# A change to a kernel

A Trainium2 kernel in raw Bass. Each change is traced through the code before it is run; then its result is given, and at the end why.

## The inputs

From the reference program:

~~~python
D_MODEL = 1024
BATCH = 1
SEQ = 256
DEPTH = 2
BRANCH_WIDTH = 512
N_BRANCHES = 3
SWA_Q_HEADS = 8
SWA_KV_HEADS = 2
SWA_GROUP = SWA_Q_HEADS // SWA_KV_HEADS
SWA_HEAD_DIM = BRANCH_WIDTH // SWA_Q_HEADS
WINDOW = 128
N_BUCKETS = 32
MAX_DISTANCE = 128
CONV_CHANNELS = BRANCH_WIDTH
CONV_WIDTH = 31
MLA_HEADS = 8
MLA_Q_RANK = 256
MLA_KV_RANK = 128
MLA_NOPE_DIM = 64
MLA_ROPE_DIM = 32
MLA_V_DIM = BRANCH_WIDTH // MLA_HEADS
ROPE_THETA = 10000.0
Q_BLOCK = 128
D_FF = 4 * D_MODEL
EPS = 1e-6
NEG_INF = -1e30
IN_SPLIT_SIZES = (
    SWA_Q_HEADS * SWA_HEAD_DIM,
    SWA_KV_HEADS * SWA_HEAD_DIM,
    SWA_KV_HEADS * SWA_HEAD_DIM,
    2 * CONV_CHANNELS,
    MLA_Q_RANK,
    MLA_KV_RANK,
    MLA_ROPE_DIM,
    N_BRANCHES * D_MODEL,
)
IN_COLS = sum(IN_SPLIT_SIZES)
IN_SPLIT_POINTS = tuple(sum(IN_SPLIT_SIZES[: i + 1]) for i in range(len(IN_SPLIT_SIZES) - 1))
DEPTH_2 = 1
GRID_W = 64
CTX_LEN = 256
H_RET = 4
RET_DK = 128
RET_DV = 128
RET_W = H_RET * RET_DV
def setup_inputs(seed=0):
    out = dict(first_inputs(seed))
    for name, value in second_inputs(seed + 1).items():
        if name != "x":
            out[name + "_2"] = value
    return out
def setup_inputs(seed=0):
    import zlib
    import numpy as np
    out = dict(_drawn_inputs(seed))
    spreads = {}
    factors = {'swa_sinks': 5.902,
     'g_q_norm': 4.025,
     'g_kv_norm': 3.303,
     'b_conv_ln': 3.579,
     'norm_mix_post_2': 4.203,
     'norm_ffn_post_2': 6.246,
     'gdn_a_log_2': 2.812,
     'ret_gn_w_2': 4.008,
     'gdn_norm_w_2': 4.677}
    for name, (base, spread) in spreads.items():
        noise = np.random.default_rng([zlib.crc32(name.encode()), seed]).standard_normal(out[name].shape)
        drawn = base * np.exp(spread * noise) if base else spread * noise
        out[name] = jnp.asarray(drawn.astype(out[name].dtype))
    for name, factor in factors.items():
        out[name] = (out[name] * factor).astype(out[name].dtype)
    return out
~~~

## The kernel

This version passes the check below. Parts that the changes do not touch are left out, as marked.

~~~python
from contextlib import ExitStack
import numpy as np
import concourse.bass as bass
import concourse.mybir as mybir
ALU = mybir.AluOpType
ACT = mybir.ActivationFunctionType
AX = mybir.AxisListType
F32 = mybir.dt.float32
I32 = mybir.dt.int32
F32R = mybir.dt.float32r
P = 128
D = 1024
T = 256
# ... lines 14 to 27 left out
RH = 4
C = 128
# ... lines 30 to 140 left out
def build(nc, stream, experts, params_once, params_layer, consts, positions, ctx_t, x_t, small, wt_rows, out):
    with ExitStack() as ctx:
# ... lines 143 to 303 left out
        MOD_FIRST = 4
# ... lines 305 to 326 left out
        def copy_bias_tile(act, i):
            act.wait_ge(s_bf, i + 1)
            nc.scalar.copy(bias_tile(i), ps[:, 2 + i, :]).then_inc(s_bc, 1)
# ... lines 330 to 348 left out
        vr = carve(6916, 4, RH, C)
        qr = carve(8964, 2, RH, C)
        qrT = carve(9988, RH, T)
# ... lines 352 to 361 left out
        ctxT = bias[:, :, :].rearrange("p h k -> p (h k)")[:, 0:KT * T].rearrange("p (k t) -> p k t", k=KT)
        sq_x = carve(23552, KT, T)
        sq2 = carve(12036, KT, 2 * T)
        bflat = bias[:, :, :].rearrange("p h k -> p (h k)")
        kr = bflat[:, 0:2048].rearrange("p (t h d) -> p t h d", t=4, h=RH)
        o_ret = bflat[:, 2048:3072].rearrange("p (t h d) -> p t h d", t=2, h=RH)
        o_gdn = qr
        stat2 = carve(11012, 2 * T)
        buf = [[carve(12036 + 3072 * d + 512 * n, RH, C) for n in range(6)] for d in range(2)]
        AT, MT, X, XT, U, PT = range(6)
# ... lines 372 to 377 left out
        r_qs = [carve(14596, RH, T), carve(15620, RH, T)]
        r_dm = carve(16644, RH, C)
        r_tmp = hT[:, 0:4, 0:C]
# ... lines 381 to 387 left out
        EARLY = [("rg", n) for n in range(4)] + [("gz", n) for n in range(4)] + [("ga", n) for n in range(4)]
        def early_home(n):
            nm, k = EARLY[n]
# ... lines 391 to 443 left out
        def C2(name, n=C, start=0):
            o = CP[name] - CP_FIRST + start
            return c2[:, o:o + n]
        la = sm[:, 0:32].rearrange("p (t c) -> p t c", t=4)
# ... lines 448 to 465 left out
        ksc = sm[:, 336:340]
        tmp_b = sm[:, 340:372].rearrange("p (t c) -> p t c", t=4)
        STEPS = [(q, s) for q in range(2) for s in range(2)]
# ... lines 469 to 475 stand in the diff
        F2 += ["gcol", "rkv100", "rkv101", "oret2", "oret3"]
        for q, s in STEPS:
            for d in range(2):
                F2 += [f"Gr{q}{s}{d}"]
            for d in range(2):
                F2 += [f"KK{q}{s}{d}", f"Br{q}{s}{d}"]
# ... lines 482 to 492 stand in the diff
                    F2 += ([f"XU{n}_{q}{s}{d}"] if n < 3 else []) + [f"UX{n}_{q}{s}{d}"]
            F2 += [f"w{q}{s}{d}" for d in range(2)] + [f"v{q}{s}{d}" for d in range(2)]
            if q:
                F2 += [f"Gq{q}{s}{d}" for d in range(2)] + [f"o{q}{s}{d}" for d in range(2)]
            F2 += [f"S{q}{s}{d}" for d in range(2)] + [f"early{3 * i + 2}"]
        F2 += [f"ga{i}" for i in range(2, 6)] + ["ryT0", "ryT1", "gyT0", "gyT1", "ga6", "ga7"]
        F2 += [f"wr{i}" for i in range(4)] + [f"wg{i}" for i in range(4)] + [f"wo{i}" for i in range(4)] + ["mnorm", "fnorm"]
        F2_AT = {name: n for n, name in enumerate(F2)}
        assert len(F2_AT) == len(F2)
        full2 = [sem(f"result_full_{b}") for b in range(8)]
        free2 = [sem(f"result_free_{b}") for b in range(8)]
        events = {name: sem(name) for name in (
            "squares", "modulated", "unit_squares", "heads_ready",
            "decay_ready", "ret_keys_scaled", "ret_scores", "ret_scores_decayed",
            "spread", "level_mask", "inverse", "u_copied", "rhs", "w_copied", "spread_q", "vnew", "queries", "tail", "heads_normed", "branch_inputs", "merged2",
# ... lines 508 to 511 left out
            "mean_squares", "roots", "x_steps", "normed", "copied", "pads_clear", "conv_inputs",
            "convs", "decay_exps",
            "ret_exps", "exponents",
# ... lines 515 to 545 left out
        def E_(name):
            return events[name]
        def b2(name):
            return F2_AT[name] % 8
        def bank2(name, *dims):
            v = ps[:, b2(name), :]
            return v if not dims else v.rearrange("p (a b) -> p a b", a=dims[0])
# ... lines 553 to 555 left out
        def got(eng, name):
            eng.wait_ge(full2[b2(name)], F2_AT[name] // 8 + 1)
        def read(eng, name):
            eng.sem_inc(free2[b2(name)], 1)
        def over(a, shape):
            return a.broadcast_to(shape)
        def heads_col(a, n=C):
            return a.rearrange("p (h o) -> p h o", o=1).broadcast_to([P, a.shape[1], n])
        def heads_row(a, h=RH):
            return a.rearrange("p (o n) -> p o n", o=1).broadcast_to([P, h, a.shape[1]])
        def second_tensor(pe):
# ... lines 567 to 589 left out
            def x_squares(src, first):
                def part(k):
                    pe.wait_ge(E_("squares"), first + k // 2)
                    return src[:, k, :]
                return part
            stats("fin", x_squares(sq_x, 1), KT, T)
            def mod_chunk(i):
                w = take().rearrange("p (f k n) -> p k f n", f=4, k=KT)
                room(pe, f"m{i}")
                for k in range(KT):
                    j = k % 4
                    mm = mul(bank2(f"m{i}", 4)[32 * j:32 * j + 32], csil_w[:, k, :], w[:, k], k < 4, k >= 4)
                done(mm, f"m{i}")
                spent()
# ... lines 604 to 609 left out
                        mm = nc.tensor.matmul(bank2(name)[:, o:o + 2], mod_row(i)[:, f * P:(f + 1) * P], lane[:, 0:2], start=True, stop=True)
                    mm.then_inc(E_("mod_turned"), 1)
                done(nc.tensor.matmul(bank2(name)[:, 64:66], mod_row(first + 3)[:, 0:P], lane[:, 0:2], start=True, stop=True), name)
            pe.wait_ge(E_("squares"), 5)
# ... lines 614 to 630 stand in the diff
                w = take()
                for h in range(4):
                    room(pe, f"{nm}{h}")
                    for k in range(KT):
                        mm = mul(bank2(f"{nm}{h}"), w[:, (h * KT + k) * P:(h * KT + k + 1) * P], hT[:, k, :], k == 0, k == KT - 1)
                    done(mm, f"{nm}{h}")
# ... lines 637 to 655 left out
            def keys_values(n):
# ... lines 657 to 660 left out
                for h in range(4):
                    mm = nc.tensor.matmul(bank2(name)[:, h * P:(h + 1) * P], r_ks[n % 2][:, h, :], vr[:, tile_of(q, s, d), h, :], start=True, stop=True)
                done(mm, name)
            xh = lambda k: hT[:, k, T:2 * T]
            token_tiles("rk", take(), range(4))
            spent()
            mod_chunk(4)
# ... lines 668 to 670 left out
            mod_chunk(5)
            features(["gqA", "gqB"], take(), xh, KT)
            spent()
            mod_chunk(6)
            conv_features("gv")
            mod_chunk(7)
# ... lines 677 to 688 left out
            mod_chunk(8)
# ... lines 690 to 692 left out
            for t in (2, 3):
                turned(f"qrT{t}", lambda h: qr[:, t - 2, h, :])
            mod_chunk(9)
# ... lines 696 to 698 left out
            mod_chunk(10)
            pe.wait_ge(E_("copied"), 4)
# ... lines 701 to 704 left out
            mod_chunk(11)
# ... lines 706 to 712 left out
            for t in range(4):
                for d, tri in enumerate(("tri_f", "tri_b")):
                    mm = nc.tensor.matmul(bank2("gcol")[:, 8 * t + 4 * d:8 * t + 4 * d + 4], C2(tri), la[:, t, 4 * d:4 * d + 4], start=True, stop=True)
            done(mm, "gcol")
# ... lines 717 to 733 stand in the diff
            def heads4(name, lhs, rhs, more=None):
                room(pe, name)
                for h in range(4):
                    y = bank2(name)[:, h * P:(h + 1) * P]
                    mm = nc.tensor.matmul(y, lhs(h), rhs(h), start=True, stop=more is None)
                    if more is not None:
                        mm = nc.tensor.matmul(y, more[0](h), more[1](h), start=False, stop=True)
                done(mm, name)
            early_chunk = [None]
            def early(n):
                if n % 4 == 0:
                    early_chunk[0] = take()
                name = f"early{n}"
                room(pe, name)
                for k in range(KT):
                    a = ((n % 4) * KT + k) * P
                    mm = mul(bank2(name)[:, 0:T], early_chunk[0][:, a:a + P], xh(k), k == 0, k == KT - 1)
                done(mm, name)
                if n % 4 == 3:
                    spent()
            for i, (q, s) in enumerate(STEPS):
# ... lines 755 to 772 stand in the diff
                        pe.wait_ge(E_("level_mask"), 2 * (4 * i + n) + d + 1)
                        if n:
# ... lines 775 to 781 stand in the diff
                        pe.wait_ge(E_("u_copied"), 2 * (3 * i + n - 1) + d + 1)
                        heads4(f"W0{n}_{q}{s}{d}", lambda h: B[U][:, h, :], lambda h: B[XT][:, h, :])
                    for d in range(2):
                        pe.wait_ge(E_("inverse"), inverse_at(i, n, 0, d))
                        heads4(f"W1{n}_{q}{s}{d}", lambda h: buf[d][U][:, h, :], lambda h: walk[d][:, h, :])
                    for d in range(2):
                        B = buf[d]
                        pe.wait_ge(E_("inverse"), inverse_at(i, n, 1, d))
                        if n < 3:
                            heads4(f"XU{n}_{q}{s}{d}", lambda h: walk[d][:, h, :], lambda h: B[U][:, h, :])
                        heads4(f"UX{n}_{q}{s}{d}", lambda h: B[U][:, h, :], lambda h: walk[d][:, h, :])
                for d in range(2):
                    B = buf[d]
                    pe.wait_ge(E_("rhs"), 2 * i + d + 1)
                    heads4(f"w{q}{s}{d}", lambda h: B[X][:, h, :], lambda h: B[XT][:, h, :])
                for d in range(2):
                    B = buf[d]
                    pe.wait_ge(E_("w_copied"), 2 * i + d + 1)
                    heads4(f"v{q}{s}{d}", lambda h: B[XT][:, h, :], lambda h: B[AT][:, h, :],
                           (lambda h: B[U][:, h, :], lambda h: state[d][:, h, :]))
                if q:
                    for d in range(2):
                        B = buf[d]
                        pe.wait_ge(E_("spread_q"), 2 * s + d + 1)
                        heads4(f"Gq{q}{s}{d}", lambda h: B[XT][:, h, :], lambda h: C2("tri_f" if d == 0 else "tri_b"))
                    for d in range(2):
                        B = buf[d]
                        pe.wait_ge(E_("vnew"), 2 * i + d + 1)
                        pe.wait_ge(E_("queries"), 2 * s + d + 1)
                        heads4(f"o{q}{s}{d}", lambda h: B[PT][:, h, :], lambda h: B[MT][:, h, :],
                               (lambda h: B[AT][:, h, :], lambda h: state[d][:, h, :]))
                for d in range(2):
                    B = buf[d]
                    pe.wait_ge(E_("vnew"), 2 * i + d + 1)
                    pe.wait_ge(E_("tail"), 2 * i + d + 1)
                    heads4(f"S{q}{s}{d}", lambda h: B[X][:, h, :], lambda h: B[MT][:, h, :])
                early(3 * i + 2)
# ... lines 819 to 821 left out
            for nm, src in (("ryT", o_ret), ("gyT", o_gdn)):
                pe.wait_ge(E_("heads_normed"), 1 if nm == "ryT" else 2)
                for t in range(2):
                    turned(f"{nm}{t}", lambda h: src[:, t, h, :])
# ... lines 826 to 836 left out
            def squares_part(first):
                def part(k):
                    pe.wait_ge(E_("squares"), first + k // 2)
# ... lines 840 to 846 left out
            for b in range(8):
                pe.wait_ge(free2[b], (len(F2) - b + 7) // 8)
            experts_tensor(pe)
        def experts_tensor(pe):
# ... lines 851 to 854 left out
                return gu[n % IN_RING][:, :].rearrange("p (m k c) -> p k m c", m=4, k=KT)[:, k]
            def weights_out(n, k, half):
                return dn[n % OUT_RING][:, :].rearrange("p (m k c) -> p k m c", m=8, k=2)[:, k, 4 * half:4 * half + 4]
            def wide(b, rows=slice(0, P)):
# ... lines 859 to 865 stand in the diff
            for t in range(2):
                for n in range(2):
                    for j in range(4):
                        z = nc.tensor.transpose(ps[:, ACC + 2 * t + n, j * P:(j + 1) * P], h2T[:, 4 * n + j, t * P:(t + 1) * P], T_("ident", P))
# ... lines 870 to 882 left out
            mm(ps[:, 3, 128:192], C2("strict_f"), sel[0], start=True, stop=True)
            mm(ps[:, 3, 192:256], ones_m, sel[0], start=True, stop=False)
            mm(ps[:, 3, 192:256], C2("strict_f"), sel[1], start=False, stop=True).then_inc(E_("tables_full"), 1)
            shared_in(1)
            pe.wait_ge(E_("routing"), 2)
            mm(ps[0:64, 2, 0:2], C2("strict_f")[0:64, 0:64], spare_n[0:64, :], start=True, stop=True).then_inc(E_("tables_full"), 1)
# ... lines 889 to 1000 left out
        def mod_row(i):
            if i < MOD_FIRST:
                return carve(24364 + 512 * i, 512)
            return (bflat[:, 2048:2560], bflat[:, 2560:3072], rope_cs[:, :, :].rearrange("p a t -> p (a t)"), T_("causal", 512))[i % 4]
        def second_scalar(act):
            link = Step(act, E_("scalar_step_2"))
            A = nc.scalar.activation
            for i in range(4):
                act.wait_ge(s_end, 4 * (LAYERS - 1) + i + 1)
                A(sq_x[:, 2 * i:2 * i + 2, :], xT[:, 2 * i:2 * i + 2, :], ACT.Square).then_inc(E_("squares"), 1)
# ... lines 1011 to 1014 left out
            def copy_mod(i):
                got(act, f"m{i}")
                if i >= 2 * MOD_FIRST:
                    act.wait_ge(E_("mod_turned"), i - MOD_FIRST + 1)
# ... lines 1019 to 1041 stand in the diff
                A(kdec[:, c:c + 1], C2("col", 1, 1 if c < 4 else 0), ACT.Exp, scale=lg)
                z = A(cdec[:, c:c + 1], lg, ACT.Exp, scale=float(C))
            z.then_inc(E_("ret_exps"), 1)
            for t in range(4):
                got(act, f"rk{t}")
                link(A(kr[:, t, :, :].rearrange("p h d -> p (h d)"), bank2(f"rk{t}"), ACT.Copy, scale=float(C ** -0.5)))
                read(act, f"rk{t}")
            act.sem_inc(E_("copied"), 1)
            copy_mod(4)
            for t in (2, 3):
                got(act, f"rq{t}")
                link(nc.scalar.copy(qr[:, t - 2, :, :].rearrange("p h d -> p (h d)"), bank2(f"rq{t}")))
                read(act, f"rq{t}")
            act.sem_inc(E_("copied"), 1)
            act.wait_ge(E_("pads_clear"), 1)
            def conv_input(name, dst, dims):
                got(act, name)
                nc.scalar.copy(dst, bank2(name, dims)).then_inc(E_("conv_inputs"), 1)
            def conv_read(name, n):
                act.wait_ge(E_("conv_inputs"), n)
                read(act, name)
# ... lines 1063 to 1065 left out
            copy_mod(5)
            for i, nm in enumerate(("gqA", "gqB")):
                conv_input(nm, gqpre[:, 2 * i:2 * i + 2, 1:T + 1], 2)
                conv_read(nm, 5 + i)
            copy_mod(6)
            for h in range(4):
                act.wait_ge(E_("convs"), h + 1)
                link(A(gkT[:, h, :], gkT[:, h, :], ACT.Silu))
                A(gkt[:, h, :, :].rearrange("p h d -> p (h d)"), gkT[:, h, :], ACT.Square).then_inc(E_("unit_squares"), 1)
# ... lines 1075 to 1077 left out
            for i in range(2):
                act.wait_ge(E_("convs"), 2 * i + 6)
                link(A(gqT[:, 2 * i:2 * i + 2, :], gqT[:, 2 * i:2 * i + 2, :], ACT.Silu))
                A(gvt[:, i, :, :].rearrange("p (a h) d -> p a (h d)", a=2), gqT[:, 2 * i:2 * i + 2, :], ACT.Square).then_inc(E_("unit_squares"), 1)
            copy_mod(7)
            got(act, "gab")
            link(nc.scalar.copy(ab, ps[:, b2("gab"), 0:64].rearrange("p (t c) -> p t c", t=4)))
            read(act, "gab")
            act.sem_inc(E_("copied"), 1)
# ... lines 1087 to 1104 left out
            act.sem_inc(E_("copied"), 1)
# ... lines 1106 to 1110 left out
            act.sem_inc(E_("decay_exps"), 1)
            copy_mod(8)
            for t in (2, 3):
                got(act, f"krT{t}")
                link(nc.scalar.copy(krT[:, :, (t - 2) * P:(t - 1) * P], bank2(f"krT{t}", 4)))
                read(act, f"krT{t}")
            for t in (2, 3):
                got(act, f"qrT{t}")
                link(nc.scalar.copy(qrT[:, :, (t - 2) * P:(t - 1) * P], bank2(f"qrT{t}", 4)))
                read(act, f"qrT{t}")
            act.sem_inc(E_("copied"), 1)
            copy_mod(9)
            for t in range(4):
                got(act, f"gkt{t}")
                link(nc.scalar.copy(gkt[:, t, :, :], bank2(f"gkt{t}", 4)))
                read(act, f"gkt{t}")
            copy_mod(10)
            act.wait_ge(E_("exponents"), 1)
            for c in range(8):
                lg = V_("ret_decay", c)
                for t in range(2):
                    z = A(r_qs[c // 4][:, c % 4, t * P:(t + 1) * P], rowb[c // 4], ACT.Exp, scale=lg)
            z.then_inc(E_("ret_exps"), 1)
            def copy_turned_values(t):
                got(act, f"gvt{t}")
                link(nc.scalar.copy(gvt[:, t, :, :], bank2(f"gvt{t}", 4)))
                read(act, f"gvt{t}")
            copy_turned_values(0)
            copy_turned_values(1)
            copy_mod(11)
            act.wait_ge(E_("exponents"), 2)
            for d in range(2):
                for h in range(4):
                    z = A((r_dm if d == 0 else r_tmp)[:, h, :], distm[d], ACT.Exp, scale=V_("ret_decay", 4 * d + h))
            z.then_inc(E_("ret_exps"), 1)
            copy_turned_values(2)
            copy_turned_values(3)
            act.sem_inc(E_("copied"), 1)
            act.wait_ge(E_("decay_ready"), 3)
            link(A(egcol, gcol, ACT.Exp))
            act.sem_inc(E_("decay_exps"), 1)
            def copy_early(n):
# ... lines 1153 to 1158 stand in the diff
                    B = buf[d]
                    act.wait_ge(E_("last"), 2 * i + d + 1)
                    A(eglast[d], glast[d], ACT.Exp)
                    link(A(etail[d], etail[d], ACT.Exp))
# ... lines 1163 to 1167 left out
                for n in range(1, 4):
                    for d in range(2):
                        got(act, f"U{n}_{q}{s}{d}")
                        link(nc.scalar.copy(buf[d][U], bank2(f"U{n}_{q}{s}{d}", 4)))
                        read(act, f"U{n}_{q}{s}{d}")
                        act.sem_inc(E_("u_copied"), 1)
                for d in range(2):
                    got(act, f"w{q}{s}{d}")
                    link(A(buf[d][U], bank2(f"w{q}{s}{d}", 4), ACT.Copy, scale=-1.0))
                    read(act, f"w{q}{s}{d}")
                    act.sem_inc(E_("w_copied"), 1)
                for d in range(2):
                    got(act, f"v{q}{s}{d}")
                    link(nc.scalar.copy(buf[d][MT], bank2(f"v{q}{s}{d}", 4)))
                    read(act, f"v{q}{s}{d}")
                    act.sem_inc(E_("vnew"), 1)
                if q:
                    for d in range(2):
                        got(act, f"Gq{q}{s}{d}")
                        link(A(buf[d][AT], bank2(f"Gq{q}{s}{d}", 4), ACT.Exp))
                        read(act, f"Gq{q}{s}{d}")
# ... lines 1189 to 1191 left out
            for i in range(2, 4):
                got(act, f"ga{i}")
                link(A(gates2(2 * i, 2), bank2(f"ga{i}", 2), ACT.Tanh, scale=0.5))
                read(act, f"ga{i}")
# ... lines 1196 to 1201 left out
            for i in range(4, 8):
                got(act, f"ga{i}")
                link(A(gates2(2 * i, 2), bank2(f"ga{i}", 2), ACT.Tanh, scale=0.5))
                read(act, f"ga{i}")
            act.sem_inc(E_("gates_ready_2"), 1)
            for i in range(4):
                got(act, f"wo{i}")
                A(sq_post[:, 2 * i:2 * i + 2, :], bank2(f"wo{i}", 2), ACT.Square, scale=0.5).then_inc(E_("squares"), 1)
            act.wait_ge(E_("mean_squares"), 12)
            A(stat3[:, 0:T], stat3[:, 0:T], ACT.Sqrt).then_inc(E_("roots"), 1)
            for i in range(4):
                act.wait_ge(E_("x_steps"), i + 5)
                A(sq_post[:, 2 * i:2 * i + 2, :], xT[:, 2 * i:2 * i + 2, :], ACT.Square).then_inc(E_("squares"), 1)
            act.wait_ge(E_("mean_squares"), 13)
            A(stat3[:, T:2 * T], stat3[:, T:2 * T], ACT.Sqrt).then_inc(E_("roots"), 1)
            for i in range(4):
# ... lines 1218 to 1220 left out
                z.then_inc(E_("modulated"), 1)
            experts_scalar(act, link)
        def experts_scalar(act, link):
# ... lines 1224 to 1226 left out
            for i in range(4):
                act.wait_ge(E_("turned"), i + 1)
                nc.scalar.copy(h2_hi[i // 2][:, 512 * (i % 2):512 * (i % 2) + 512], ps[:, 4 + i, :]).then_inc(E_("h2_rounded"), 1)
# ... lines 1230 to 1234 left out
            def copy_hidden(dst, bank, n):
                act.wait_ge(E_("hidden_turned"), n)
                nc.scalar.copy(dst, ps[:, bank, 0:256].rearrange("p (k s) -> p k s", k=2)).then_inc(E_("hidden_copied"), 1)
            for t in range(2):
                copy_hidden(hidT[:, t, :, :], t, t + 1)
            def copy_gathered(g, i):
                act.wait_ge(E_("gathered"), 4 * g + i + 1)
                nc.scalar.copy(xg[g % 2][:, 2 * i:2 * i + 2, :], ps[:, 1, :].rearrange("p (k s) -> p k s", k=2)).then_inc(E_("gathered_copied"), 1)
            for i in range(4):
                copy_gathered(0, i)
            for i in range(UNITS):
# ... lines 1246 to 1254 left out
                for half in range(2):
# ... lines 1256 to 1258 left out
                    nc.scalar.copy(y_hi[:, 512 * half:512 * half + 512], ps[:, 2 + half, :]).then_inc(E_("y_by_scalar"), 1)
# ... lines 1260 to 1264 left out
            z.then_inc(E_("squares"), 1)
# ... lines 1266 to 1306 left out
        def second_vector(dve):
            link = Step(dve, E_("vector_step_2"))
            tt, ts, stt = nc.vector.tensor_tensor, nc.vector.tensor_scalar, nc.vector.scalar_tensor_tensor
            cp, red = nc.vector.tensor_copy, nc.vector.tensor_reduce
# ... lines 1311 to 1361 left out
            dve.wait_ge(E_("copied"), 2)
# ... lines 1363 to 1381 left out
            def scale_keys(n):
# ... lines 1383 to 1386 left out
                tt(r_ks[n % 2], kr[:, tile_of(q, s, d), :, :], heads_col(kdec[:, 4 * d:4 * d + 4]), ALU.mult).then_inc(E_("ret_keys_scaled"), 1)
# ... lines 1388 to 1396 left out
            def unit_root(h):
# ... lines 1398 to 1400 left out
                read(dve, name)
# ... lines 1402 to 1404 left out
            dve.wait_ge(E_("copied"), 3)
            dt_ = vec[:, VP["dt_bias"]:VP["dt_bias"] + 8].rearrange("p (o c) -> p o c", o=1).broadcast_to([P, 4, 8])
            link(tt(la, ab[:, :, 0:8], dt_, ALU.add))
            link(ts(tmp_s, la, -1.0, None, ALU.mult))
            link(tt(tmp_s, tmp_s, la, ALU.min))
            link(ts(la, la, 0.0, None, ALU.max))
# ... lines 1411 to 1422 left out
            dve.wait_ge(E_("ret_exps"), 1)
            scale_keys(0)
            dve.wait_ge(E_("copied"), 4)
            scale_keys(1)
            add_mod("mt1", 4 * MOD_FIRST, 8 * MOD_FIRST, ())
            dve.wait_ge(E_("decay_exps"), 1)
            link(tt(la, la, tmp_s, ALU.add))
            ea = ealog.rearrange("p (o c) -> p o c", o=1).broadcast_to([P, 4, 8])
            link(ts(la, la, -1.0, None, ALU.mult))
            link(tt(la, la, ea, ALU.mult))
# ... lines 1433 to 1436 left out
            for n, (q, s, d) in enumerate(RET_STEPS):
                if n == 4:
                    add_mod("mt2", 8 * MOD_FIRST, 48, (4,))
# ... lines 1440 to 1445 stand in the diff
                    dve.sem_inc(E_("decay_ready"), 1)
                name = f"rkv{q}{s}{d}"
                got(dve, name)
                dst = r_prev[d][d if q == 0 else 1 - d]
                for h in range(4):
                    kvh = bank2(name)[:, h * P:(h + 1) * P]
                    if prev[d] is None:
                        z = cp(dst[:, h, :], kvh)
                    else:
                        z = stt(dst[:, h, :], prev[d][:, h, :], cdec[:, 4 * d + h:4 * d + h + 1], kvh, ALU.mult, ALU.add)
                link(z)
                prev[d] = dst
# ... lines 1458 to 1490 stand in the diff
                    cp(buf[d][X], heads_col(beta[:, t, e])).then_inc(E_("spread"), 1)
                    tt(be[d], beta[:, t, e], egcol[:, t, e], ALU.mult)
                for d in range(2):
                    t = tile_of(q, s, d)
                    e = slice(4 * d, 4 * d + 4)
                    g = f"{q}{s}{d}"
                    B = buf[d]
                    tri = heads_row(C2("tri_f" if d == 0 else "tri_b"))
# ... lines 1499 to 1501 left out
                    cp(glast[d], lastcol)
                    tt(etail[d], lastcol, gcol[:, t, e], ALU.subtract)
                    link(tt(B[PT], Gr, heads_col(gcol[:, t, e]), ALU.subtract))
                    read(dve, "Gr" + g)
# ... lines 1506 to 1508 left out
                for d in range(2):
                    g = f"{q}{s}{d}"
                    B = buf[d]
                    strict = heads_row(C2("strict_f" if d == 0 else "strict_b"))
                    got(dve, "KK" + g)
                    link(tt(B[AT], bank2("KK" + g, 4), strict, ALU.mult))
                    read(dve, "KK" + g)
                    got(dve, "Br" + g)
                    link(tt(B[AT], B[AT], bank2("Br" + g, 4), ALU.mult))
                    read(dve, "Br" + g)
# ... lines 1519 to 1521 left out
                    link(tt(B[MT], B[AT], heads_row(C2(lev)), ALU.mult))
                    dve.sem_inc(E_("level_mask"), 1)
                for d in range(2):
                    B = buf[d]
                    tt(B[XT], heads_row(T_("ident", P)), B[MT], ALU.subtract)
                for n in range(4):
                    for d in range(2):
                        B = buf[d]
                        g = f"{n}_{q}{s}{d}"
                        if n == 0:
                            got(dve, "U" + g)
                            link(tt(B[X], heads_row(T_("ident", P)), bank2("U" + g, 4), ALU.subtract))
                            read(dve, "U" + g)
# ... lines 1535 to 1552 left out
                    for w in range(2) if n else ():
                        for d in range(2):
                            name = f"W{w}{n}_{q}{s}{d}"
                            got(dve, name)
                            link(tt(walk[d], buf[d][XT], bank2(name, 4), ALU.subtract))
                            read(dve, name)
                            dve.sem_inc(E_("inverse"), 1)
                    for d in range(2) if n else ():
                        B = buf[d]
                        g = f"{n}_{q}{s}{d}"
                        if n < 3:
                            got(dve, "XU" + g)
                            link(tt(B[X], B[X], bank2("XU" + g, 4), ALU.subtract))
                            read(dve, "XU" + g)
                        got(dve, "UX" + g)
                        link(tt(B[XT], B[XT], bank2("UX" + g, 4), ALU.subtract))
                        read(dve, "UX" + g)
                        dve.sem_inc(E_("inverse" if n < 3 else "rhs"), 1)
                for d in range(2):
                    t = tile_of(q, s, d)
                    got(dve, f"w{q}{s}{d}")
                    link(tt(buf[d][X], gkt[:, t, :, :], heads_col(etail[d]), ALU.mult))
                    dve.sem_inc(E_("tail"), 1)
                if q:
                    for d in range(2):
                        t = tile_of(q, s, d)
                        got(dve, f"v{q}{s}{d}")
                        link(cp(buf[d][XT], heads_col(la[:, t, 4 * d:4 * d + 4])))
                        dve.sem_inc(E_("spread_q"), 1)
                    for d in range(2):
                        t = tile_of(q, s, d)
                        dve.wait_ge(E_("gq_exp"), 2 * s + d + 1)
                        link(tt(buf[d][AT], buf[d][AT], gqT[:, :, (t - 2) * P:(t - 1) * P], ALU.mult))
                        dve.sem_inc(E_("queries"), 1)
                    for d in range(2):
                        t = tile_of(q, s, d)
                        got(dve, f"o{q}{s}{d}")
                        o = o_gdn[:, t - 2, :, :]
                        if s == 0:
                            link(cp(o, bank2(f"o{q}{s}{d}", 4)))
                        else:
                            link(tt(o, o, bank2(f"o{q}{s}{d}", 4), ALU.add))
                        read(dve, f"o{q}{s}{d}")
                for d in range(2):
                    name = f"S{q}{s}{d}"
                    got(dve, name)
                    for h in range(4):
# ... lines 1600 to 1605 stand in the diff
                col = lambda a: a.rearrange("p (g o) -> p g o", o=1).broadcast_to([P, 8, C])
                if n == 0:
                    link(red(r8b, o3, AX.X, ALU.add))
                    link(ts(r8b, r8b, 1.0 / C, None, ALU.mult))
# ... lines 1610 to 1618 left out
            for nm, dst, g, z_ in (("ryT", ryT, "ret_gn", rgT), ("gyT", gyT, "gdn_norm", gzT)):
                for t in range(2):
                    got(dve, f"{nm}{t}")
                    for k in range(4):
                        z = stt(dst[:, k, t * P:(t + 1) * P], bank2(f"{nm}{t}")[:, k * P:(k + 1) * P], V_(g, k), z_[:, k, t * P:(t + 1) * P], ALU.mult, ALU.mult)
                    link(z)
                    read(dve, f"{nm}{t}")
                dve.sem_inc(E_("branch_inputs"), 1)
            dve.wait_ge(E_("gates_ready_2"), 2)
            for n, nm in enumerate(("wr", "wg")):
                for i in range(4):
                    name = f"{nm}{i}"
# ... lines 1631 to 1634 left out
                    read(dve, name)
                    if n:
                        tt(m, m, g, ALU.add).then_inc(E_("merged2"), 1)
            for i in range(4):
                got(dve, f"wo{i}")
                dve.wait_ge(E_("squares"), i + 10)
# ... lines 1641 to 1643 left out
                read(dve, f"wo{i}")
            got(dve, "mnorm")
            inv(stat3[:, 0:T], bank2("mnorm")[:, 0:T], D)
            read(dve, "mnorm")
            nc.vector.reciprocal(stat3[:, 0:T], stat3[:, 0:T]).then_inc(E_("mean_squares"), 1)
            dve.wait_ge(E_("roots"), 12)
            for i in range(4):
                pair2 = slice(2 * i, 2 * i + 2)
                link(tt(mo[:, pair2, :], mo[:, pair2, :], heads_row(stat3[:, 0:T], 2), ALU.mult))
# ... lines 1653 to 1658 left out
            for i in range(4):
                pair2 = slice(2 * i, 2 * i + 2)
                tt(h2T[:, pair2, :], xT[:, pair2, :], heads_row(stat3[:, T:2 * T], 2), ALU.mult).then_inc(E_("normed"), 1)
# ... lines 1662 to 1779 left out
            spread = lambda a, n: a.rearrange("p (j o) -> p j o", o=1).broadcast_to([P, 16, n])
# ... lines 1781 to 1791 left out
            cp(token_of[0:UNITS, :], ps[0:UNITS, 2, 0:P]).then_inc(E_("routing"), 1)
# ... lines 1793 to 1810 left out
            dve.wait_ge(E_("squares"), 18)
# ... lines 1812 to 2081 left out
        def gate_conv(act, l):
            act.wait_ge(s_cv, at(l, 1, 1))
            act.wait_ge(s_cl, at(l, 2, 1))
            nc.scalar.activation(upad[:, :, 0:T], conv[:, :, :], ACT.Square).then_inc(s_cc, 1)
# ... lines 2086 to 2093 left out
        def _(act):
            link = Step(act, a_chain)
            for l in range(LAYERS):
# ... lines 2097 to 2099 left out
                for i in range(4):
# ... lines 2101 to 2105 left out
                    nc.scalar.activation(sq_in[:, 2 * i:2 * i + 2, :], xT[:, 2 * i:2 * i + 2, :], ACT.Square).then_inc(s_sq, 1)
# ... lines 2107 to 2113 left out
                nc.scalar.copy(kv[:, :, :], pair("kv")).then_inc(free[bank_of("kv")], 1)
# ... lines 2115 to 2118 left out
                nc.scalar.activation(csq[:, 0:2, :], pair("cq"), ACT.Square).then_inc(s_cq, 1)
                nc.scalar.copy(cqT[:, :, :], pair("cq")).then_inc(free[bank_of("cq")], 1)
                wait_full(act, "ckv", l)
                nc.scalar.activation(csq[:, 2, :], pair("ckv")[:, 0, :], ACT.Square).then_inc(s_cq, 1)
# ... lines 2123 to 2174 left out
                def copy_turned(n):
# ... lines 2176 to 2178 left out
                    nc.scalar.copy(pT[:, n % 2, :], ps[:, T_BANK + n % 2, 0:384]).then_inc(s_pt, 1)
                def copy_y(m):
                    act.wait_ge(s_pv, at(l, 16, 2 * m + 2))
                    y = m if m < 4 else 4 + m
                    nc.scalar.copy(yT[:, y, :], ps[:, Y_BANK + m % 2, 0:T]).then_inc(s_y, 1)
# ... lines 2184 to 2197 left out
                def round_half(n):
# ... lines 2199 to 2202 left out
                    nc.scalar.copy(w_hi[:, n % 3, :], slot_raw[c % SLOTS][:, (n % 2) * 2048:(n % 2) * 2048 + 2048]).then_inc(s_wh, 1)
# ... lines 2204 to 2211 left out
                nc.scalar.activation(sq_mlp[:, :, :], xT[:, :, :], ACT.Square).then_inc(s_sq, 1)
                if l == LAYERS - 1:
                    act.dma_start(ctxT, ctx_t).then_inc(E_("loads2"), 16)
                for i in range(16):
# ... lines 2216 to 2220 left out
                    nc.scalar.activation(ff_hi[:, 2 * i:2 * i + 2, :], relu[:, i % 2, :].rearrange("p (h t) -> p h t", h=2), ACT.Square).then_inc(s_hh, 1)
# ... lines 2222 to 2569 left out
    got = r.results[0]["out_0"]
    return np.ascontiguousarray(got.transpose(2, 1, 0).reshape(1, T, D))
~~~

## The check

Each version is built for the chip and then run in the instruction-level simulator with its race detector on. The run must end, and the outputs must be finite and agree with the reference within bounds. A version can fail by a data race, a semaphore race, a deadlock, NaN or inf, wrong values, a read of memory that it has not written, or a refusal by the build. The simulator fills memory that was never written with NaN and refuses most reads of bytes that still belong to an earlier tile.

## Change 1, to the kernel above

~~~diff
--- before.py
+++ after.py
@@ -469,7 +469,7 @@
         def tile_of(q, s, d):
             return 2 * q + (s if d == 0 else 1 - s)
         RET_STEPS = [(q, s, d) for q, s in STEPS[:3] for d in range(2)]
-        F2 = ["fin", "cnorm", "m0", "xnorm"] + [f"m{i}" for i in range(1, MOD_FIRST)] + ["mt0"] + [f"rk{t}" for t in range(4)]
+        F2 = ["fin", "cnorm", "m0", "m1", "xnorm"] + [f"m{i}" for i in range(2, MOD_FIRST)] + ["mt0"] + [f"rk{t}" for t in range(4)]
         F2 += ["m4", "rq2", "rq3"] + [f"gk{h}" for h in range(4)] + ["m5", "gqA", "gqB", "m6"] + [f"gv{h}" for h in range(4)] + ["m7", "gab"]
         F2 += [f"l2k{h}" for h in range(4)] + ["rv0", "rv1", "l2qA", "l2qB", "rv2", "rv3", "mt1", "m8", "krT2", "krT3", "qrT2", "qrT3", "m9"]
         F2 += [f"gkt{t}" for t in range(4)] + ["m10", "rkv000", "rkv001", "gvt0", "gvt1", "m11", "rkv010", "rkv011", "gvt2", "gvt3", "mt2"]
@@ -482,11 +482,11 @@
             if q:
                 F2 += [f"KQ{q}{s}{d}" for d in range(2)]
             i = STEPS.index((q, s))
-            F2 += [f"early{3 * i}"]
+            F2 += [f"early{3 * i}"] if i else ["early0", "early1"]
             for n in range(4):
                 F2 += [f"U{n}_{q}{s}{d}" for d in range(2)]
                 if n == 0:
-                    F2 += [f"early{3 * i + 1}"]
+                    F2 += [f"early{3 * i + 1}"] if i else []
                     continue
                 F2 += [f"W{w}{n}_{q}{s}{d}" for w in range(2) for d in range(2)]
                 for d in range(2):
@@ -614,17 +614,19 @@
             stats("cnorm", lambda k: sq2[:, k, T:2 * T], KT, T)
             pe.wait_ge(s_csil, 1)
             mod_chunk(0)
+            mod_chunk(1)
             stats("xnorm", x_squares(sq2[:, :, 0:T], 6), KT, T)
-            for i in range(1, MOD_FIRST):
+            for i in range(2, MOD_FIRST):
                 mod_chunk(i)
             turn_mod("mt0", 0)
-            pe.wait_ge(E_("modulated"), 1)
             def token_tiles(nm, w, tiles):
                 for t in tiles:
                     room(pe, f"{nm}{t}")
                     if nm == "rk" and t == 2:
                         pe.wait_ge(E_("normed"), 2)
                     for k in range(KT):
+                        if nm == "rk" and t == 0 and k % 2 == 0:
+                            pe.wait_ge(E_("modulated"), k // 2 + 1)
                         mm = mul(bank2(f"{nm}{t}"), hT[:, k, t * P:(t + 1) * P], w[:, k * 512:(k + 1) * 512], k == 0, k == KT - 1)
                     done(mm, f"{nm}{t}")
             def conv_features(nm):
@@ -717,17 +719,20 @@
             keys_values(4)
             keys_values(5)
             for t in (2, 3):
-                pe.wait_ge(E_("ret_scores_decayed"), t - 1)
                 name = f"oret{t}"
                 o = (t - 2) * P
                 room(pe, name)
                 for h in range(4):
                     mm = nc.tensor.matmul(bank2(name)[:, h * P:(h + 1) * P], krT[:, h, o:o + P], qrT[:, h, o:o + P], start=True, stop=True)
                 mm.then_inc(E_("ret_scores"), 1)
-                pe.wait_ge(E_("ret_scores_decayed"), t)
+            def ret_out(t):
+                name = f"oret{t}"
+                o = (t - 2) * P
+                decayed = (r_tmp, r_dm)[t - 2]
+                pe.wait_ge(E_("ret_scores_decayed"), t - 1)
                 for h in range(4):
                     y = bank2(name)[:, h * P:(h + 1) * P]
-                    nc.tensor.matmul(y, r_tmp[:, h, :], vr[:, t, h, :], start=True, stop=False)
+                    nc.tensor.matmul(y, decayed[:, h, :], vr[:, t, h, :], start=True, stop=False)
                     nc.tensor.matmul(y, r_qs[0][:, h, o:o + P], r_prev[0][t - 2][:, h, :], start=False, stop=False)
                     mm = nc.tensor.matmul(y, r_qs[1][:, h, o:o + P], r_prev[1][t - 2][:, h, :], start=False, stop=True)
                 done(mm, name)
@@ -755,18 +760,26 @@
                 def keys(d):
                     t = tile_of(q, s, d)
                     return lambda h: gkT[:, h, t * P:(t + 1) * P]
+                if i == 0:
+                    for d in range(2):
+                        heads4(f"KK{q}{s}{d}", keys(d), keys(d))
+                    ret_out(2)
                 for d in range(2):
                     pe.wait_ge(E_("spread"), 4 * i + d + 1)
                     heads4(f"Gr{q}{s}{d}", lambda h: buf[d][U][:, h, :], lambda h: C2("tri_f" if d == 0 else "tri_b"))
+                if i == 0:
+                    ret_out(3)
+                    early(0)
                 for d in range(2):
-                    heads4(f"KK{q}{s}{d}", keys(d), keys(d))
+                    if i:
+                        heads4(f"KK{q}{s}{d}", keys(d), keys(d))
                     pe.wait_ge(E_("spread"), 4 * i + d + 3)
                     heads4(f"Br{q}{s}{d}", lambda h: buf[d][X][:, h, :], lambda h: T_("ident", P))
                 if q:
                     for d in range(2):
                         t = tile_of(q, s, d)
                         heads4(f"KQ{q}{s}{d}", keys(d), lambda h: gqT[:, h, (t - 2) * P:(t - 1) * P])
-                early(3 * i)
+                early(3 * i if i else 1)
                 for n in range(4):
                     for d in range(2):
                         B = buf[d]
@@ -775,7 +788,8 @@
                             pe.wait_ge(E_("inverse"), inverse_at(i, n - 1, 2, d))
                         heads4(f"U{n}_{q}{s}{d}", lambda h: B[MT][:, h, :], lambda h: B[X][:, h, :] if n else T_("ident", P))
                     if n == 0:
-                        early(3 * i + 1)
+                        if i:
+                            early(3 * i + 1)
                         continue
                     for d in range(2):
                         B = buf[d]
@@ -859,7 +873,7 @@
                 return ps[rows, b, :].rearrange("p (m c) -> p m c", m=4)
             for t in range(2):
                 for k in range(KT):
-                    pe.wait_ge(E_("modulated"), 2 + k // 2)
+                    pe.wait_ge(E_("modulated"), 5 + k // 2)
                     z = mm(ps[:, 2, 64 * t:64 * t + 64], h2T[:, k, t * P:(t + 1) * P],
                            w_small[:, 128 + 64 * k:192 + 64 * k], start=(k == 0), stop=(k == KT - 1))
             z.then_inc(E_("tables_full"), 1)
@@ -1019,23 +1033,23 @@
                 nc.scalar.copy(mod_row(i), bank2(f"m{i}")).then_inc(E_("mod_rows"), 1)
                 act.wait_ge(E_("mod_rows"), i + 1)
                 read(act, f"m{i}")
+            A(sq2[:, :, T:2 * T], ctxT, ACT.Square).then_inc(E_("squares"), 1)
             act.wait_ge(E_("mean_squares"), 1)
             A(stat2[:, 0:T], stat2[:, 0:T], ACT.Sqrt).then_inc(E_("roots"), 1)
-            A(sq2[:, :, T:2 * T], ctxT, ACT.Square).then_inc(E_("squares"), 1)
             for i in range(4):
                 act.wait_ge(E_("x_steps"), i + 1)
                 A(sq2[:, 2 * i:2 * i + 2, 0:T], xT[:, 2 * i:2 * i + 2, :], ACT.Square).then_inc(E_("squares"), 1)
             act.wait_ge(E_("mean_squares"), 2)
             A(stat2[:, T:2 * T], stat2[:, T:2 * T], ACT.Sqrt).then_inc(E_("roots"), 1)
-            copy_mod(0)
+            for i in range(MOD_FIRST):
+                copy_mod(i)
             act.wait_ge(E_("mean_squares"), 3)
             A(stat2[:, 0:T], stat2[:, 0:T], ACT.Sqrt).then_inc(E_("roots"), 1)
-            for i in range(1, MOD_FIRST):
-                copy_mod(i)
             act.wait_ge(E_("normed"), 1)
             for k in range(KT):
                 z = A(hT[:, k, 0:T], hT[:, k, 0:T], ACT.Identity, bias=modT[:, k, 1:2], scale=gmix[:, 0, k:k + 1])
-            z.then_inc(E_("modulated"), 1)
+                if k % 2:
+                    z.then_inc(E_("modulated"), 1)
             act.wait_ge(E_("loads2"), 48)
             for c in range(8):
                 lg = V_("ret_decay", c)
@@ -1153,6 +1167,11 @@
                 got(act, f"early{n}")
                 link(nc.scalar.copy(early_home(n), bank2(f"early{n}")[:, 0:T]))
                 read(act, f"early{n}")
+            for t in (2, 3):
+                got(act, f"oret{t}")
+                link(nc.scalar.copy(o_ret[:, t - 2, :, :], bank2(f"oret{t}", 4)))
+                read(act, f"oret{t}")
+            act.sem_inc(E_("copied"), 1)
             for i, (q, s) in enumerate(STEPS):
                 for d in range(2):
                     g = f"{q}{s}{d}"
@@ -1440,6 +1459,14 @@
                     tt(gpost, vec[:, VP["mix_post"]:VP["mix_post"] + 8], modT[:, 16:24, 0], ALU.mult)
                     tt(gffn, vec[:, VP["ffn_pre"]:VP["ffn_pre"] + 8], modT[:, 32:40, 0], ALU.mult)
                     link(tt(gpost2, vec[:, VP["ffn_post"]:VP["ffn_post"] + 8], modT[:, 40:48, 0], ALU.mult))
+                    dve.wait_ge(E_("ret_exps"), 3)
+                    tt(r_dm, r_dm, heads_row(C2("tri_f")), ALU.mult)
+                    link(tt(r_tmp, r_tmp, heads_row(C2("tri_b")), ALU.mult))
+                    link(tt(r_dm, r_dm, r_tmp, ALU.add))
+                    dve.wait_ge(E_("copied"), 5)
+                    for way in range(2):
+                        z = tt(r_qs[way], r_qs[way], qrT, ALU.mult)
+                    link(z)
                     got(dve, "gcol")
                     link(cp(gcol, ps[:, b2("gcol"), 0:32].rearrange("p (t c) -> p t c", t=4)))
                     read(dve, "gcol")
@@ -1458,33 +1485,25 @@
                 read(dve, name)
                 if n + 2 < len(RET_STEPS):
                     scale_keys(n + 2)
-            dve.wait_ge(E_("ret_exps"), 2)
-            dve.wait_ge(E_("copied"), 5)
-            for d in range(2):
-                z = tt(r_qs[d], r_qs[d], qrT, ALU.mult)
-            link(z)
-            dve.wait_ge(E_("ret_exps"), 3)
-            tt(r_dm, r_dm, heads_row(C2("tri_f")), ALU.mult)
-            link(tt(r_tmp, r_tmp, heads_row(C2("tri_b")), ALU.mult))
-            link(tt(r_dm, r_dm, r_tmp, ALU.add))
-            dve.sem_inc(E_("ret_scores_decayed"), 1)
             for t in (2, 3):
                 name = f"oret{t}"
                 dve.wait_ge(E_("ret_scores"), t - 1)
-                link(tt(r_tmp, r_dm, bank2(name, 4), ALU.mult))
+                link(tt((r_tmp, r_dm)[t - 2], r_dm, bank2(name, 4), ALU.mult))
                 dve.sem_inc(E_("ret_scores_decayed"), 1)
-                got(dve, name)
-                link(cp(o_ret[:, t - 2, :, :], bank2(name, 4)))
-                read(dve, name)
-            dve.wait_ge(E_("decay_exps"), 2)
+            dve.wait_ge(E_("copied"), 6)
+            for d in range(2):
+                cp(buf[d][U], heads_col(la[:, tile_of(0, 0, d), 4 * d:4 * d + 4])).then_inc(E_("spread"), 1)
             for d in range(2):
                 z = nc.vector.memset(state[d], 0.0)
             link(z)
+            got(dve, "oret3")
+            dve.wait_ge(E_("decay_exps"), 2)
             for i, (q, s) in enumerate(STEPS):
-                for d in range(2):
-                    t = tile_of(q, s, d)
-                    e = slice(4 * d, 4 * d + 4)
-                    cp(buf[d][U], heads_col(la[:, t, e])).then_inc(E_("spread"), 1)
+                if i:
+                    for d in range(2):
+                        t = tile_of(q, s, d)
+                        e = slice(4 * d, 4 * d + 4)
+                        cp(buf[d][U], heads_col(la[:, t, e])).then_inc(E_("spread"), 1)
                 for d in range(2):
                     t = tile_of(q, s, d)
                     e = slice(4 * d, 4 * d + 4)
@@ -1600,6 +1619,7 @@
                         z = stt(state[d][:, h, :], state[d][:, h, :], eglast[d][:, h:h + 1], bank2(name)[:, h * P:(h + 1) * P], ALU.mult, ALU.add)
                     link(z)
                     read(dve, name)
+            dve.wait_ge(E_("copied"), 7)
             for n, o in enumerate((o_ret, o_gdn)):
                 o3 = o.rearrange("p t h d -> p (t h) d")
                 q3 = oh.rearrange("p t h d -> p (t h) d")
~~~

### Trace

1. The hunks in diff order.
 - F2: `m1` moves before `xnorm`; for step 0 `early1` follows `early0`.
 - PE: `mod_chunk(1)` goes before the `xnorm` stats. The single `modulated` wait becomes four waits inside `rk0`.
 - PE: `oret` is split into scores and `ret_out(t)`, which reads `r_tmp` for t=2 and `r_dm` for t=3.
 - PE step 0: order is now KK, KK, ret_out(2), Gr, Gr, ret_out(3), early(0), Br, Br, early(1), U0.
 - PE experts: the `modulated` wait becomes `5 + k // 2`.
 - ACT: the ctx square moves ahead of the first Sqrt, the four `copy_mod` go before the third Sqrt, and there are four `modulated` increments.
 - ACT: it now copies `oret2`/`oret3` to `o_ret` and increments `copied`.
 - DVE: the decay products move to n == 4; the U spread and state memset move before `got(dve, "oret3")`; there is a `copied` 7 wait at the end.

2. F2 positions. fin 0, cnorm 1, m0 2, m1 3, xnorm 4, m2 5, m3 6, mt0 7, rk0 8. PE issues in that order. ACT copies m0..m3, then waits `mean_squares` 3. Could that close a cycle? m2 and m3 come after xnorm on PE, and xnorm needs only `squares` 6..9, which ACT has issued before the copies. Banks 5 and 6 are on their first use. `mt0` needs four `mod_rows`, which ACT gives without the third root. On the old code those copies came after root 3, so DVE already had to finish `mean_squares` 3 before `mt0`. No cycle.

3. Squares count. sq_x gives 1..4, ctx gives 5, x gives 6..9; PE waits 5 for cnorm and 6 onward for xnorm. The ctx square no longer follows `mean_squares` 1. It writes `sq2`, words 12036 to 16132, disjoint from `sq_x` at 23552 and `stat2` at 11012. ACT has already waited all four `s_end` values. The wait for the `ctxT` load is not among the printed moved lines; lines 1011 to 1014 are left out, so that ordering cannot be read off.

4. `mod_row(0)` to `mod_row(2)` cover 24364 to 25900, inside `sq_x` (23552 to 25600). Does an earlier copy overwrite squares that fin still reads? m0's full signal comes after the fin matmuls on PE, whose matmuls complete in program order by the Trainium skill's TensorE page. Closed.

5. `modulated`. ACT increments on k = 1, 3, 5, 7, making 4. PE in rk0 waits 1 at k=0, 2 at k=2, 4 at k=6; each covers chunks k and k+1, as ACT is strict FIFO. rk is the first user of hT after the removed wait among the printed calls. The last norm adds 4 more, values 5..8, and the experts wait 5, 6, 7, 8. Consistent.

6. Later F2 positions: mt2 60, gcol 61, rkv100 62, rkv101 63, oret2 64 (bank 0), oret3 65 (bank 1), Gr000 66 (2), Gr001 67 (3), KK000 68 (4), Br000 69 (5), KK001 70 (6), Br001 71 (7), early0 72 (0), early1 73 (1), U0 74 and 75 (2, 3). PE's order differs from F2, but does any bank see two names in the wrong order? Bank 0 has oret2 then early0; bank 1 oret3 then early1; 2 and 3 have Gr then U0. All are issued in that order. KK000 needs mt2 read and KK001 needs rkv100 read, both done inside DVE's RET loop, which waits on nothing from KK.

7. Score banks. The score matmuls post `ret_scores` 1 and 2; DVE waits t - 1, multiplies, and posts `ret_scores_decayed` 1 and 2. PE's `ret_out(t)` waits t - 1, so it overwrites the bank only after DVE's read. While DVE reads bank 0, PE writes bank 1. The old extra increment of `ret_scores_decayed` before the loop is gone, and the wait values drop to match.

8. In-place product. `link(tt((r_tmp, r_dm)[t - 2], r_dm, bank2(name, 4), ALU.mult))`: t=2 writes `r_tmp` and keeps `r_dm`; t=3 overwrites `r_dm` with its own product. PE reads `r_tmp` for t=2 and `r_dm` for t=3. The values are the same as before.

9. DVE at n == 4 waits `ret_exps` 3 and `copied` 5. ACT's third `ret_exps` needs `copy_mod(11)` and `exponents` 2. mt2 has just been consumed, so m11 was copied. No increment of `exponents` stands in the printed RET loop or directly after it, and the old DVE waited for `ret_exps` 3 right after the loop, so it is not produced later on DVE. `copied` printed increments: rk 1, rq 2, gab 3, line 1105 4, krT/qrT 5, gvt 6, new 7. Thus 5 covers `qrT`, 6 the gvt copies and 7 `o_ret`. The dropped `ret_exps` 2 wait is implied by 3.

10. Deadlock around step 0. PE: KK, ret_out(2) on decayed 1, Gr on spread 1 and 2, ret_out(3) on decayed 2. DVE posts decayed 1 and 2, waits `copied` 6, posts spread 1 and 2, then waits for oret3. ACT reaches `copied` 6 without oret, posts `decay_exps` 2 after `decay_ready` 3 from n == 4, then copies oret2 and oret3. early(0) needs oret2 released, early(1) oret3; ACT does both before its step loop. No cycle.

11. Spread counts. Step 0: U copies give 1, 2; X copies give 3, 4. Gr waits 1, 2 and Br waits 3, 4. For i=3 the U copies give 13, 14. Match.

12. SBUF overlap of the early U write. U0 is 12036 + 2048 = 14084 to 14596; U1 is 17156 to 17668. `r_qs` is 14596 to 16644 and `r_dm` 16644 to 17156: both touch U only at an edge. `ret_scores` 2 proves PE is past `keys_values(5)`, so `r_ks` is free. `r_prev` is still read by `ret_out`; its place, like `state`'s, is in left-out lines.

13. Other writes to live regions. X1 (16132 to 16644) lies in `r_qs[1]`, PT0 and AT1 in `r_qs[0]`, XT1 is `r_dm`. All these writes come after `got(dve, "oret3")`, which is the last matmul of `ret_out(3)`. Closed.

14. `o_ret` is bflat 2048 to 3072, also mod rows 4, 5, 8 and 9. Those rows were turned by mt1 and mt2, before oret on PE. DVE reads `o_ret` only after `copied` 7. ACT releases each oret bank once; DVE's extra `got` releases nothing, so the final `free2` totals hold.

15. Early chunk: `early(0)` takes the weights, and `early(1)` uses the same chunk. Takes keep their order. `early_home` and the ACT lines that call `copy_early` are left out, but early1 needs only oret3's release, given before the loop.

16. Forecast: every count and bank order printed agrees. The riskiest access is the spread into `buf[d][U]` while `ret_out` still reads; the printed carves put it beside `r_qs` and `r_dm`, and the remaining overwrites are closed by `got(dve, "oret3")`. The residue is the unseen addresses of `r_prev` and `state`, and the ctx load wait. A pass is expected.

Verdict before the run: it passes the check (chance of passing: 77 in 100).

### Result

The version passed the check. It also gave the right result on a Trainium2 chip.

## Why change 1 passed

A near version deadlocked:

~~~text
DeadlockException: Deadlock detected!
simulate(): machine quiescent with 41 timeline(s) still parked — deadlock:
  Core 0: PE waits for ACT, ACT waits for PE.
  Core 0: PE is stuck at I-8585 (Matmult, kernel.py:743): result_free_6 (Sem172) is 7 and mus
~~~

From that version to this one:

~~~diff
--- before.py
+++ after.py
@@ -1465,6 +1465,6 @@
                     link(tt(r_dm, r_dm, r_tmp, ALU.add))
                     dve.wait_ge(E_("copied"), 5)
-                    for d in range(2):
-                        z = tt(r_qs[d], r_qs[d], qrT, ALU.mult)
+                    for way in range(2):
+                        z = tt(r_qs[way], r_qs[way], qrT, ALU.mult)
                     link(z)
                     got(dve, "gcol")
~~~

The risky place is the `r_qs` scaling, moved inside `for n, (q, s, d) in enumerate(RET_STEPS):` at n == 4. There `d` is 0 and is still needed for `name = f"rkv{q}{s}{d}"`, `dst` and `prev[d]`. The line that protects it is `for way in range(2):`.

The near version wrote `for d in range(2):`, which leaves `d` at 1. Iteration 4 then takes and releases `rkv101` instead of `rkv100`, and iteration 5 does so again. `rkv100`, entry 62 of F2, bank 6, is never released. Its next user, `KK001`, is entry 70, so `room` needs 8 releases on `result_free_6`. The eight earlier names there are 6, 14, ..., 62, so one missing release gives 7, the value in the message. PE therefore stops, likely in `heads4` for `KK001`, before `ret_out(2)`; ACT likely waits for `oret2`. The message is cut off and names neither.

The rule is Python's rebinding of a loop name, taken from the code. The removed scaling stood after the loop, where reusing `d` was harmless. In the passing version, step 6's release order then holds, and `copied` 6 and `got(dve, "oret3")` order the later overwrites.

The trace in hindsight. The forecast was right, and steps 6 and 10 decided it: bank order and no wait cycle. Step 6 says the releases are "both done inside DVE's RET loop", which is true, but it was not tested against the loop variable that the inserted code could have rebound.

Step 4 is false: rows "cover 24364 to 25900, inside `sq_x`"; `sq_x` ends at 25600, so row 2 runs 300 words past it. Step 2 is false where all four copies "came after root 3": `copy_mod(0)` came before it.

Step 3's ctx load, step 5's last norm, step 12's `r_prev` and `state`, and step 15's `early_home` rested on left-out lines. The pass shows no fault there in the simulator; the chip gave the right result in its run.

To carry over. When straight-line code is moved into a loop that builds names from its variables, check that no inner loop rebinds them, then recount the releases of each named bank.
